# A change to a kernel

A Trainium2 kernel in raw Bass. Each change is traced through the code before it is run; then its result is given, and at the end why.

## The inputs

From the reference program:

~~~python
D_MODEL = 1024
BATCH = 1
SEQ = 1024
DEPTH = 1
DEC_BATCH = 8
DEC_SEQ = 8
PAST_LEN = 1024
PAGE_SIZE = 128
N_HEADS = 16
HEAD_DIM = 64
N_KV_HEADS = 4
GQA_GROUP = N_HEADS // N_KV_HEADS
WINDOW = 128
ATTN_BLOCK = WINDOW
Q_DIM = N_HEADS * HEAD_DIM
KV_DIM = N_KV_HEADS * HEAD_DIM
N_BUCKETS = 32
MAX_EXACT = N_BUCKETS // 2
MAX_DISTANCE = 128
D_CONV = D_MODEL
CONV_WIDTH = 31
N_GROUPS = 4
EXPERTS_PER_GROUP = 8
N_EXPERTS = N_GROUPS * EXPERTS_PER_GROUP
TOP_K = 2
D_EXPERT = 256
MOE_BLOCK = 128
EPS = 1e-6
IN_DIM = 2 * D_CONV + Q_DIM + 2 * KV_DIM + 2 * D_MODEL
SPLITS = [D_CONV, 2 * D_CONV, 2 * D_CONV + Q_DIM, 2 * D_CONV + Q_DIM + KV_DIM,
          2 * D_CONV + Q_DIM + 2 * KV_DIM, 2 * D_CONV + Q_DIM + 2 * KV_DIM + D_MODEL]
kernel_name = "hybrid_conformer_swa_hmoe_step"
_drawn_inputs = setup_inputs
def setup_inputs(seed: int = 0) -> dict:
    key = jax.random.key(seed)
    ks = jax.random.split(key, 28)
    def nrm(k, shape, scale):
        return jax.random.normal(k, shape, jnp.float32) * scale
    return {
        "x_prompt": nrm(ks[0], (BATCH, SEQ, D_MODEL), 1.0),
        "x_sample": nrm(ks[1], (DEC_BATCH, DEC_SEQ, D_MODEL), 1.0),
        "state_conv": nrm(ks[2], (DEC_BATCH, CONV_WIDTH - 1, D_CONV), 0.5),
        "cache_k": nrm(ks[3], (DEC_BATCH, WINDOW, N_KV_HEADS, HEAD_DIM), 1.0),
        "cache_v": nrm(ks[4], (DEC_BATCH, WINDOW, N_KV_HEADS, HEAD_DIM), 1.0),
        "norm_attn_g": 1.0 + nrm(ks[5], (D_MODEL,), 0.05),
        "w_in": nrm(ks[6], (D_MODEL, IN_DIM), D_MODEL ** -0.5),
        "q_norm_g": 1.0 + nrm(ks[7], (HEAD_DIM,), 0.05),
        "k_norm_g": 1.0 + nrm(ks[8], (HEAD_DIM,), 0.05),
        "rel_bias": nrm(ks[9], (N_BUCKETS, N_HEADS), 0.5),
        "attn_sinks": nrm(ks[10], (N_HEADS,), 0.5),
        "w_dw": nrm(ks[11], (CONV_WIDTH, D_CONV), CONV_WIDTH ** -0.5),
        "b_dw": nrm(ks[12], (D_CONV,), 0.02),
        "conv_ln_g": 1.0 + nrm(ks[13], (D_CONV,), 0.05),
        "conv_ln_b": nrm(ks[14], (D_CONV,), 0.02),
        "w_conv_out": nrm(ks[15], (D_CONV, D_MODEL), D_CONV ** -0.5),
        "b_conv_out": nrm(ks[16], (D_MODEL,), 0.02),
        "w_attn_out": nrm(ks[17], (Q_DIM, D_MODEL), Q_DIM ** -0.5),
        "w_out": nrm(ks[18], (D_MODEL, D_MODEL), D_MODEL ** -0.5),
        "norm_ffn_g": 1.0 + nrm(ks[19], (D_MODEL,), 0.05),
        "w_grp": nrm(ks[20], (D_MODEL, N_GROUPS), D_MODEL ** -0.5),
        "b_grp": nrm(ks[21], (N_GROUPS,), 0.01),
        "w_router": nrm(ks[22], (D_MODEL, N_EXPERTS), D_MODEL ** -0.5),
        "b_router": nrm(ks[23], (N_EXPERTS,), 0.01),
        "w_gate": nrm(ks[24], (N_EXPERTS, D_MODEL, D_EXPERT), D_MODEL ** -0.5),
        "w_up": nrm(ks[25], (N_EXPERTS, D_MODEL, D_EXPERT), D_MODEL ** -0.5),
        "w_down": nrm(ks[26], (N_EXPERTS, D_EXPERT, D_MODEL), D_EXPERT ** -0.5),
    }
def setup_inputs(seed=0):
    import zlib
    import numpy as np
    out = dict(_drawn_inputs(seed))
    spreads = {}
    factors = {'q_norm_g': 2.931,
     'attn_sinks': 7.774,
     'conv_ln_b': 3.376,
     'b_grp': 23.667,
     'b_router': 2.704}
    for name, (base, spread) in spreads.items():
        noise = np.random.default_rng([zlib.crc32(name.encode()), seed]).standard_normal(out[name].shape)
        drawn = base * np.exp(spread * noise) if base else spread * noise
        out[name] = jnp.asarray(drawn.astype(out[name].dtype))
    for name, factor in factors.items():
        out[name] = (out[name] * factor).astype(out[name].dtype)
    return out
~~~

## The kernel

This version passes the check below. Parts that the changes do not touch are left out, as marked.

~~~python
from contextlib import ExitStack
import numpy as np
import concourse.bass as bass
from concourse import mybir
F32 = mybir.dt.float32
F16 = mybir.dt.float16
I32 = mybir.dt.int32
U32 = mybir.dt.uint32
ALU = mybir.AluOpType
ACT = mybir.ActivationFunctionType
AX = mybir.AxisListType
ds = bass.ds
P = 128
D = 1024
KC = D // P
SEQ = 1024
# ... lines 17 to 21 left out
THIRD = 364
TM = 3 * THIRD
TS = NSEQ * DSEQ
# ... lines 25 to 28 left out
KVW = NKV * HD
# ... lines 30 to 35 left out
TAPS = 31
# ... lines 37 to 49 left out
EPS = 1e-6
# ... lines 51 to 63 left out
def attention_phase(nc, sem, g, A):
    with ExitStack() as c:
        def sb(name, shape, dt):
            return c.enter_context(nc.sbuf_tensor(name, shape, dt))
# ... lines 68 to 87 left out
        sq = sb("a_sq", [P, D + KVW], F32)
# ... lines 89 to 122 left out
        w_high, w_low, sum_done, mean_done, rstd_done, xg_done, xT_done, x_high, xT_free = (
            sem("n_" + n) for n in ("w_high", "w_low", "sum", "mean", "rstd", "xg", "xT", "high", "xT_free"))
# ... lines 125 to 157 left out
        def _(sp):
# ... lines 159 to 167 left out
            sp.dma_start(g.ident[:], A["c_ident"]).then_inc(id_ld, 16)
# ... lines 169 to 201 left out
        def _(pool):
            def x_root(t):
                pool.wait_ge(mean_done, t + 1)
                pool.tensor_tensor(x_rstd[:, t:t + 1], x_ms[:, t:t + 1], g.neg_half[:, 0:1], ALU.pow).then_inc(rstd_done, 1)
            pool.memset(g.neg_half[:], -0.5).then_inc(half_done, 1)
# ... lines 207 to 213 left out
            pool.dma_start(A["dist_dram"].rearrange("(c h) r -> h c r", h=NH),
                           by_dist[:].unsqueeze(1).to_broadcast([NH, COPIES, RW])).then_inc(dist_st, 16)
            def root(t):
                pool.wait_ge(ms_done, t + 1)
                pool.wait_ge(k2_done, t)
                pool.tensor_tensor(rs[:], ms[:], g.neg_half[:, 0:NH + NKV], ALU.pow).then_inc(rs_done, 1)
# ... lines 220 to 249 left out
        def _(act):
# ... lines 251 to 255 left out
            def w_cut(k):
                act.wait_ge(w_ld[k % 4], 16 * (k // 4 + 1))
                act.activation(w_h[:, k], w_in[k % 4], ACT.Copy, scale=S_W).then_inc(w_high, 1)
            def x_turned(t):
                act.wait_ge(xT_done, t + 1)
                act.activation(g.xnT_h[:, :, t * P:(t + 1) * P], psT[:], ACT.Copy, scale=S_X).then_inc(x_high, 1)
# ... lines 262 to 269 left out
            def squares(t):
# ... lines 271 to 273 left out
                act.activation(sq[:, 0:KVW], slot(qkv, t)[:, 0:KVW], ACT.Square).then_inc(sq_done, 1)
            def turned(dst, use):
                act.wait_ge(T_done, use + 1)
                act.activation(dst, psT[:], ACT.Copy, scale=S_X).then_inc(T_high, 1)
            def split_qkv(t):
                act.wait_ge(T_done, use_q(t) + 1)
                act.activation(qT_h[:], psT[:], ACT.Copy, scale=gq64[:, 0:1]).then_inc(T_high, 1)
                act.wait_ge(kT_done, t + 1)
                act.wait_ge(o_done, 4 * t)
                for half in range(2):
                    r = slice(half * HD, (half + 1) * HD)
                    dst = kz_h[r, ds(t % 2, 1), half].rearrange("p a k n -> p (a k) n")
                    act.activation(dst, psO[r], ACT.Copy, scale=S_X).then_inc(kv_high, 1)
                act.activation(slot(v_h, t), slot(qkv, t)[:, D + KVW:QKVW], ACT.Copy, scale=S_X).then_inc(kv_high, 1)
# ... lines 288 to 329 left out
            def turned_p(t, grp, first):
# ... lines 331 to 334 left out
                act.activation(pT_h[:, grp % 2, 0:n], psT[:, 0:n], ACT.Copy, scale=S_X).then_inc(T_high, 1)
# ... lines 336 to 361 left out
        def _(dve):
            dve.memset(kz_h[:], 0.0).then_inc(setup_done, 1)
            dve.memset(kz_l[:], 0.0).then_inc(setup_done, 1)
            def x_scale(t):
                dve.wait_ge(sum_done, t + 1)
                dve.tensor_scalar(x_ms[:, t:t + 1], x_ss[:, t:t + 1], 1.0 / D, EPS, ALU.mult, ALU.add).then_inc(mean_done, 1)
# ... lines 368 to 370 left out
            def w_rest(k):
                dve.wait_ge(w_high, k + 1)
                dve.scalar_tensor_tensor(w_l[:, k], w_in[k % 4], S_W, w_h[:, k], op0=ALU.mult,
                                         op1=ALU.subtract).then_inc(w_low, 1)
            def x_low(t):
                dve.wait_ge(x_high, t + 1)
                dve.scalar_tensor_tensor(g.xnT_l[:, :, t * P:(t + 1) * P], psT[:], S_X, g.xnT_h[:, :, t * P:(t + 1) * P],
                                         op0=ALU.mult, op1=ALU.subtract).then_inc(xT_free, 1)
            def mean_squares(t):
                dve.wait_ge(sq_done, t + 1)
                dve.tensor_reduce(ss[:], sq[:].rearrange("p (h d) -> p h d", d=HD), AX.X, ALU.add).then_inc(ss_done, 1)
                dve.wait_ge(ss_done, t + 1)
                dve.tensor_scalar(ms[:], ss[:], 1.0 / HD, EPS, ALU.mult, ALU.add).then_inc(ms_done, 1)
            def norms(t):
                dve.wait_ge(rs_done, t + 1)
                dve.tensor_tensor(qn[:].rearrange("p (h d) -> p h d", d=HD),
                                  slot(qkv, t)[:, 0:D].rearrange("p (h d) -> p h d", d=HD),
                                  rs[:, 0:NH].unsqueeze(2).to_broadcast([P, NH, HD]), ALU.mult).then_inc(qn_done, 1)
                dve.tensor_tensor(slot(kn, t).rearrange("p (h d) -> p h d", d=HD),
                                  slot(qkv, t)[:, D:D + KVW].rearrange("p (h d) -> p h d", d=HD),
                                  rs[:, NH:].unsqueeze(2).to_broadcast([P, NKV, HD]), ALU.mult).then_inc(qn_done, 1)
                dve.wait_ge(qn_done, 2 * t + 2)
                dve.tensor_tensor(slot(kn, t).rearrange("p (h d) -> p h d", d=HD), slot(kn, t).rearrange("p (h d) -> p h d", d=HD),
                                  gk[:].unsqueeze(1).to_broadcast([P, NKV, HD]), ALU.mult).then_inc(kn_done, 1)
                dve.wait_ge(kn_done, t + 1)
                dve.tensor_scalar(k2[:], slot(kn, t).rearrange("p (h d) -> p h d", d=HD).unsqueeze(2)
                                  .to_broadcast([P, NKV, 2, HD]), 1.0, None, ALU.mult).then_inc(k2_done, 1)
            def low_turned(dst, high, use):
                dve.wait_ge(T_high, use + 1)
                dve.scalar_tensor_tensor(dst, psT[:, 0:dst.shape[1]], S_X, high, op0=ALU.mult,
                                         op1=ALU.subtract).then_inc(T_free, 1)
            def split_qkv(t):
                dve.wait_ge(T_high, use_q(t) + 1)
                dve.scalar_tensor_tensor(qT_l[:], psT[:], gq64[:, 0:1], qT_h[:], op0=ALU.mult,
                                         op1=ALU.subtract).then_inc(T_free, 1)
                dve.wait_ge(kv_high, 3 * t + 3)
                for half in range(2):
                    r = slice(half * HD, (half + 1) * HD)
                    dve.scalar_tensor_tensor(kz_l[r, ds(t % 2, 1), half].rearrange("p a k n -> p (a k) n"), psO[r], S_X,
                                             kz_h[r, ds(t % 2, 1), half].rearrange("p a k n -> p (a k) n"),
                                             op0=ALU.mult, op1=ALU.subtract).then_inc(kv_low, 1)
                dve.scalar_tensor_tensor(slot(v_l, t), slot(qkv, t)[:, D + KVW:QKVW], S_X, slot(v_h, t),
                                         op0=ALU.mult, op1=ALU.subtract).then_inc(kv_low, 1)
            def logits(t, grp, lo):
# ... lines 415 to 425 left out
                dve.tensor_tensor(sk[:, s], ntop[:, s], nsink[:, grp * GQ:(grp + 1) * GQ],
                                  ALU.subtract).then_inc(sk_done, 1)
            def denominator(t, grp):
# ... lines 429 to 433 left out
                dve.reciprocal(rden[:, s], dent[:, s]).then_inc(rden_done, 1)
# ... lines 435 to 518 left out
        def _(pe):
# ... lines 520 to 577 left out
            def turn_o(t):
                pe.wait_ge(T_free, use_o(t))
                pe.wait_ge(o_norm, 4 * t)
                for k in range(KC):
                    last = pe.transpose(psT[:, k, :], o_n[:, k * P:(k + 1) * P], g.ident[:])
                last.then_inc(T_done, 1)
            def turn_p(t, grp, first):
# ... lines 585 to 587 left out
                if first:
                    for r in range(GQ):
                        last = pe.transpose(psT[:, r, :], prob[:, s, r, P:], g.ident[:])
                else:
                    for r in range(GQ):
                        for own in range(2):
                            last = pe.transpose(psT[:, 2 * r + own, :], prob[:, s, r, own * P:(own + 1) * P],
                                                g.ident[:])
# ... lines 596 to 666 left out
            for k in range(KC):
                last = pe.transpose(psT[:, k, :], o_n[:, k * P:(k + 1) * P], g.ident[:])
            last.then_inc(T_done, 1)
def conv_phase(nc, sem, g, A):
    with ExitStack() as c:
        def sb(name, shape, dt):
            return c.enter_context(nc.sbuf_tensor(name, shape, dt))
# ... lines 674 to 676 left out
        gate = g.gate
        gate_b = sb("c_gate_b", [P, TM], F32)
        region = sb("c_region", [P, 5 * TM], F32)
        glu = region[:, 0:2 * GLU_W].rearrange("p (a n) -> p a n", a=2)
        th = region[:, 2 * GLU_W:2 * GLU_W + TM]
        a_s = region[:, 2 * GLU_W + TM:2 * GLU_W + 2 * TM]
        taps = sb("c_taps", [P, KC, TAPS], F32)
        vecs = sb("c_vecs", [P, 3, KC], F32)
        halves = sb("c_halves", [P, 2, KC], F32)
        ones = sb("c_ones", [P, P], F32)
        y = g.y
        sq = g.caT[:].rearrange("p a k n -> p (a k n)").bitcast(F32).rearrange("p (k n) -> p k n", k=KC)
# ... lines 689 to 698 stand in the diff
        def take(n):
            used[0] += n
            return room[:, used[0] - n:used[0]]
        def take32(n):
            used[0] += 2 * n
            return room32[:, used[0] // 2 - n:used[0] // 2]
# ... lines 705 to 714 left out
        ps_q = psm[0:HD].rearrange("p a (b m) -> p a b m", b=NSEQ)
        ps_k = psa[0:HD, 0, 0:NKV * TS].rearrange("p (a l n) -> p a l n", a=2, l=2)
        ps_s = psm[:, :, 0:2 * SW].rearrange("p a (h n) -> p a h n", h=2)
        ps_t = psm[:].rearrange("p a (u n) -> p a u n", u=4)
        ps_n = psm[0:HS].rearrange("p a (u n) -> p a u n", u=4)
        ps_o = psm[:, 0].rearrange("p (u d) -> p u d", u=SU)
        ps_oT = psm[0:HD].rearrange("d a (r n) -> d a r n", r=GQ)
        y_odd = room32[:, 4 * SEQ + 128:6 * SEQ + 128].rearrange("p (a n) -> p a n", a=2)
        prods = room32[:, SEQ:SEQ + TAPS * TS].rearrange("p (n j) -> p n j", j=TAPS)
# ... lines 724 to 732 left out
        def sample_oT(buf, r):
            rows = slice((r % 2) * HD, (r % 2 + 1) * HD)
            return buf[rows, :, SEQ:SEQ + TS].rearrange("d (a g e) n -> d a g e n", a=2, e=2)[:, :, :, r // 2]
        def sample_oT_ps(r):
            return ps_oT[:, :, r].rearrange("d a (g n) -> d a g n", g=2)
        w_ld, w_high, w_low = sem("c_w_ld"), sem("c_w_high"), sem("c_w_low")
        taps_ld, vec_ld, hist_ld, hist_st, setup = (
            sem("c_taps"), sem("c_vec"), sem("c_hist"), sem("c_hist_st"), sem("c_setup"))
        hist_ps = sem("c_hist_ps")
        b_mm, a_mm, ga_mm, ex_mm = sem("c_b"), sem("c_a"), sem("c_ga"), sem("c_ex")
        th_done, a_out, glu_done = sem("c_th"), sem("c_aout"), sem("c_glu")
# ... lines 744 to 751 stand in the diff
        o32 = rstd[:, 0:D]
        gates = region[:, 0:4 * TM].rearrange("p (a i n) -> p a i n", a=2, i=2)
        m_bias = sb("m_bias", [P, KC], F32)
        m_conv = g.f_new[:, 0:2 * THIRD].rearrange("p (a n) -> p a n", a=2)
        m_u = gate[:, 2 * THIRD:3 * THIRD]
        m_sum = gate[:, 0:2 * THIRD].rearrange("p (a n) -> p a n", a=2)
        m_banks = (psm[:, 0, 0:THIRD], psm[:, 1, 0:THIRD], psb[:, 0, 0:THIRD], psb[:, 1, 0:THIRD])
# ... lines 759 to 762 left out
        y_sum = room32[:, SEQ + TAPS * TS:SEQ + TAPS * TS + TM]
# ... lines 764 to 775 left out
        def thirds(buf):
            return buf.rearrange("p (s n) -> p s n", s=3)
# ... lines 778 to 805 left out
        def _(pool):
            pool.wait_ge(setup, 1)
            def history(k):
# ... lines 809 to 815 left out
                pool.dma_start(glu[:, p, HIST + SEQ:].rearrange("p a (b n) -> p (a b) n", b=NSEQ)[:, :, 0:HIST],
                               A["stateT"][ds(k * P, P)]).then_inc(hist_ld, 16)
                pool.wait_ge(glu_done, 2 * k + 2)
                pool.dma_start(A["sc_prompt"][ds(k * P, P), :],
                               glu[:, p, SEQ:SEQ + HIST].rearrange("p a n -> p (a n)")).then_inc(hist_ps, 16)
                pool.dma_start(A["sc_sample"][ds(k * P, P)],
                               glu[:, p, HIST + SEQ:].rearrange("p a (b n) -> p (a b) n", b=NSEQ)
                               [:, :, DSEQ:]).then_inc(hist_st, 16)
            def add_up(k, p):
                pool.wait_ge(tap_done, NTAP * k)
                pool.sem_inc(add_go, 1)
                pool.dma_start(row(y, k - 1)[:, 0:SEQ], y_odd[:, 1 - p], accum_op=ALU.add).then_inc(odd_added, 16)
                pool.wait_ge(odd_added, 16 * k)
                if isinstance(k, int):
                    pool.dma_start(y_sum, row(y, 0)).then_inc(sum_done, 16)
                else:
                    pool.wait_ge(sum_done, 16 * (k - 1))
                    pool.sem_inc(add_go, 1)
                    pool.dma_start(y_sum, row(y, k - 1), accum_op=ALU.add).then_inc(sum_done, 16)
            history(0)
            history(1)
            add_up(1, 1)
            with pool.Fori(1, KC // 2) as u:
# ... lines 839 to 844 stand in the diff
            pool.wait_ge(s_vnew_st, 16)
            by_chunk = A["gates"].rearrange("(i j) p n -> j p i n", i=2)
            pool.wait_ge(ga_st, 16 * KC)
            pool.wait_ge(u_done, KC)
            for j in range(KC):
                pool.wait_ge(v_st, 16 * (j + 1))
# ... lines 851 to 854 left out
        def _(act):
            def cut(n, pos):
                act.wait_ge(w_ld, 16 * n + 16)
                act.activation(w_h[:, pos], slot32(n).rearrange("p (k m) -> p k m", k=KC), ACT.Copy,
                               scale=S_W).then_inc(w_high, 1)
            def glu_b(k):
                act.wait_ge(b_mm, k + 1)
                act.wait_ge(glu_done, 2 * k)
                act.activation(thirds(th), psb[:, :, 0:THIRD], ACT.Tanh, scale=0.5 * UNSCALE).then_inc(th_done, 1)
            def glu_a(k):
                act.wait_ge(a_mm, k + 1)
                act.activation(thirds(a_s), psa[:, :, 0:THIRD], ACT.Copy, scale=0.5 * UNSCALE).then_inc(a_out, 1)
            def first_taps(k, p):
# ... lines 868 to 870 left out
                act.activation(row(y, k)[:, 0:SEQ], glu[:, p, 0:SEQ], ACT.Identity,
# ... lines 872 to 876 left out
                act.activation(y_odd[:, p], glu[:, p, 1:1 + SEQ], ACT.Copy,
                               scale=taps[:, ds(k, 1), 1:2].rearrange("p a b -> p (a b)")).then_inc(odd_done, 1)
            def sample_taps(k, p):
# ... lines 880 to 882 left out
                seqs = glu[:, p, HIST + SEQ:].rearrange("p (b n) -> p b n", b=NSEQ)
                for j in range(TAPS):
# ... lines 885 to 889 left out
                    else:
                        act.activation(out, seqs[:, :, j:j + DSEQ], ACT.Copy, scale=tap).then_inc(prod_done, 1)
            def gate_a_leaves(k):
                act.wait_ge(ga_mm, k + 1)
                act.wait_ge(ga_st, 16 * k)
                act.activation(thirds(gate[:]), psb[:, :, 0:THIRD], ACT.Tanh, scale=0.5 * UNSCALE).then_inc(ga_out, 1)
                act.wait_ge(ga_out, k + 1)
                act.dma_start(A["gates"][ds(k, 1)].rearrange("a p n -> (a p) n"), gate[:]).then_inc(ga_st, 16)
            def gate_b_leaves(i, bank):
                act.wait_ge(ex_mm, 2 * i + 1)
                act.wait_ge(v_st, 16 * i)
                act.activation(thirds(gate_b[:]), bank[:, :, 0:THIRD], ACT.Tanh, scale=0.5 * UNSCALE).then_inc(gb_out, 1)
# ... lines 902 to 904 left out
            def sample_operands():
                act.wait_ge(s_q_mm, 1)
                for a in range(2):
                    act.activation(s_qT_h[a * HD:(a + 1) * HD], ps_q[:, a], ACT.Copy,
                                   scale=g.gq64[0:HD, 0:1]).then_inc(s_q_high, 1)
                act.wait_ge(s_k_mm, 1)
                for a in range(2):
                    act.activation(s_kn_h[a * HD:(a + 1) * HD], ps_k[:, a], ACT.Copy, scale=S_X).then_inc(s_kn_high, 1)
                act.activation(s_kT_h, g.s_kT, ACT.Copy, scale=S_X).then_inc(s_kT_high, 1)
                cut(1, 1)
                act.activation(s_v_h, g.s_v, ACT.Copy, scale=S_X).then_inc(s_v_high, 1)
                for h in range(2):
                    act.activation(s_vn_h[:, h], g.v_s[HS * h:HS * h + HS, :], ACT.Copy, scale=S_X).then_inc(s_vn_high, 1)
# ... lines 918 to 924 left out
            def sample_probs():
                for bank in range(2):
                    act.wait_ge(s_pT_mm, bank + 1)
                    act.activation(s_pT_h[:, 4 * bank:4 * bank + 4], ps_t[:, bank], ACT.Copy, scale=S_X).then_inc(s_pT_high, 1)
            def sample_new_probs():
                for bank in range(2):
                    act.wait_ge(s_pn_mm, bank + 1)
                    act.activation(s_pn_h[:, 4 * bank:4 * bank + 4], ps_n[:, bank], ACT.Copy, scale=S_X).then_inc(s_pn_high, 1)
            def sample_out():
                act.wait_ge(s_oT_mm, 1)
                for r in range(GQ):
                    act.activation(sample_oT(g.oT_h, r), sample_oT_ps(r), ACT.Copy, scale=S_X).then_inc(s_oT_high, 1)
            def chunk(u, p, first=False):
# ... lines 938 to 947 left out
                cut(4 * k + 4, 0)
                cut(4 * k + 5, 1)
# ... lines 950 to 953 left out
                cut(4 * k + 6, 2)
                sample_taps(k, p)
                if p == 0:
                    gate_b_leaves(u, psa)
                else:
                    act.wait_ge(ex_mm, 2 * u + 2)
                cut(4 * k + 7, 3)
                if p == 1:
                    store_v(u)
            cut(0, 0)
            sample_operands()
            cut(2, 2)
            cut(3, 3)
# ... lines 967 to 970 left out
                    chunk(u, p)
            gate_b_leaves(4, psb)
            cut(36, 0)
            act.wait_ge(ex_mm, 10)
            cut(37, 1)
            store_v(4)
# ... lines 977 to 990 stand in the diff
                               bias=halves[:, 1, ds(k, 1)]).then_inc(zt, 1)
                act.activation(slot(work2, k), row(y, k), ACT.Identity, scale=vecs[:, 1, ds(k, 1)],
                               bias=vecs[:, 2, ds(k, 1)]).then_inc(zi, 1)
            def swish_high(k):
                act.wait_ge(u_done, k + 1)
                act.activation(row(g.caT_h, k), row(y, k), ACT.Copy, scale=0.5 * S_X).then_inc(hi_done, 1)
# ... lines 997 to 1002 left out
            gate_b_leaves(6, psb)
            cut(40, 0)
            for k in range(3, KC):
                swish(k)
                swish_high(k - 1)
                if k == 5:
                    store_v(6)
                    cut(41, 1)
            swish_high(KC - 1)
            gate_b_leaves(7, psb)
# ... lines 1013 to 1018 left out
            def merged_high(j, s):
                n = 3 * j + s
                act.wait_ge(m_done, n + 1)
                act.activation(g.mT_h[:, j, s * THIRD:(s + 1) * THIRD], m_sum[:, n % 2], ACT.Copy,
                               scale=0.5 * S_X).then_inc(m_hi, 1)
            def cut_out(j):
                act.wait_ge(m_o_ld, 16 * j + 16)
                act.activation(g.wo_h[:, j], o32, ACT.Copy, scale=S_W).then_inc(m_o_high, 1)
            act.wait_ge(m_b_ld, 16)
            act.wait_ge(ex_mm, 16)
            act.wait_ge(s_knew_st, 16)
            act.wait_ge(s_vnew_st, 16)
            for j in range(KC):
                merged_out(j, 0)
                if j < KC - 2:
                    cut(42 + j, (42 + j) % 4)
                merged_high(j, 0)
                merged_out(j, 1)
                cut_out(j)
                merged_high(j, 1)
                merged_out(j, 2)
                merged_high(j, 2)
        @block.vector
# ... lines 1042 to 1047 stand in the diff
                dve.wait_ge(w_high, n + 1)
                dve.scalar_tensor_tensor(w_l[:, pos], slot32(n).rearrange("p (k m) -> p k m", k=KC), S_W,
                                         w_h[:, pos], op0=ALU.mult, op1=ALU.subtract).then_inc(w_low, 1)
            def gated(i):
                dve.wait_ge(ex_mm, 2 * i + 2)
                dve.wait_ge(gb_out, i + 1)
                dve.scalar_tensor_tensor(thirds(gate_b[:]), thirds(gate_b[:]), 1.0, psa[:, :, 0:THIRD], op0=ALU.add,
                                         op1=ALU.mult).then_inc(v_out, 1)
            def chunk(k, p):
# ... lines 1057 to 1059 left out
                dve.scalar_tensor_tensor(glu[:, p, HIST:HIST + SEQ], th[:, 0:SEQ], 1.0, a_s[:, 0:SEQ],
                                         op0=ALU.add, op1=ALU.mult).then_inc(glu_done, 1)
                seqs = glu[:, p, HIST + SEQ:].rearrange("p (b n) -> p b n", b=NSEQ)
                dve.scalar_tensor_tensor(seqs[:, :, HIST:], th[:, SEQ:T].rearrange("p (b i) -> p b i", b=NSEQ), 1.0,
                                         a_s[:, SEQ:T].rearrange("p (b i) -> p b i", b=NSEQ),
                                         op0=ALU.add, op1=ALU.mult).then_inc(glu_done, 1)
            def sample_operands():
                for a in range(2):
                    rows = slice(a * HD, (a + 1) * HD)
                    dve.wait_ge(s_q_high, a + 1)
                    dve.scalar_tensor_tensor(s_qT_l[rows], ps_q[:, a], g.gq64[0:HD, 0:1], s_qT_h[rows],
                                             op0=ALU.mult, op1=ALU.subtract).then_inc(s_q_low, 1)
                dve.wait_ge(s_kn_high, 2)
                for a in range(2):
                    rows = slice(a * HD, (a + 1) * HD)
                    dve.scalar_tensor_tensor(s_kn_l[rows], ps_k[:, a], S_X, s_kn_h[rows],
                                             op0=ALU.mult, op1=ALU.subtract).then_inc(s_kn_low, 1)
                dve.wait_ge(s_kT_high, 1)
                dve.scalar_tensor_tensor(s_kT_l, g.s_kT, S_X, s_kT_h, op0=ALU.mult, op1=ALU.subtract).then_inc(s_kT_low, 1)
                low(1, 1)
                dve.wait_ge(s_v_high, 1)
                dve.scalar_tensor_tensor(s_v_l, g.s_v, S_X, s_v_h, op0=ALU.mult, op1=ALU.subtract).then_inc(s_v_low, 1)
                for h in range(2):
                    dve.wait_ge(s_vn_high, h + 1)
                    dve.scalar_tensor_tensor(s_vn_l[:, h], g.v_s[HS * h:HS * h + HS, :], S_X, s_vn_h[:, h],
                                             op0=ALU.mult, op1=ALU.subtract).then_inc(s_vn_low, 1)
            def sample_softmax():
                for grp in range(NKV):
                    dve.wait_ge(s_mm, grp + 1)
                    dve.scalar_tensor_tensor(s_p[:, 2 * grp:2 * grp + 2], ps_s[:, grp % 2], 1.0 / (S_X * S_X * 8.0),
                                             g.s_bias[:, grp:grp + 1].to_broadcast([P, 2, SW]),
# ... lines 1091 to 1095 left out
                sink_b = g.s_nsink[:].unsqueeze(2).to_broadcast([P, NKV, 2])
# ... lines 1097 to 1100 left out
                dve.tensor_tensor(s_st[:, 2].rearrange("p (g h) -> p g h", h=2),
                                  s_st[:, 1].rearrange("p (g h) -> p g h", h=2), sink_b, ALU.subtract).then_inc(s_stat, 1)
                dve.memset(y[:, :, T:TM], 0.0).then_inc(setup, 1)
                dve.wait_ge(vec_ld, 16)
                dve.tensor_scalar(halves[:], vecs[:, 1:3], 0.5, None, ALU.mult).then_inc(setup, 1)
# ... lines 1106 to 1108 left out
                dve.reciprocal(s_st[:, 6], s_st[:, 5]).then_inc(s_stat, 1)
            def sample_probs():
                for bank in range(2):
                    dve.wait_ge(s_pT_high, bank + 1)
                    dve.scalar_tensor_tensor(s_pT_l[:, 4 * bank:4 * bank + 4], ps_t[:, bank], S_X,
                                             s_pT_h[:, 4 * bank:4 * bank + 4], op0=ALU.mult,
                                             op1=ALU.subtract).then_inc(s_pT_low, 1)
            def sample_new_probs():
                for bank in range(2):
                    dve.wait_ge(s_pn_high, bank + 1)
                    dve.scalar_tensor_tensor(s_pn_l[:, 4 * bank:4 * bank + 4], ps_n[:, bank], S_X,
                                             s_pn_h[:, 4 * bank:4 * bank + 4], op0=ALU.mult,
                                             op1=ALU.subtract).then_inc(s_pn_low, 1)
            def sample_norm():
                dve.wait_ge(s_o_mm, 1)
                dve.wait_ge(s_stat, 5)
                dve.scalar_tensor_tensor(s_on, ps_o, 1.0 / (S_X * S_X),
                                         s_st[:, 6].unsqueeze(2).to_broadcast([P, SU, HD]), op0=ALU.mult,
                                         op1=ALU.mult).then_inc(s_o_norm, 1)
            def sample_out():
                dve.wait_ge(s_oT_high, GQ)
                for r in range(GQ):
                    dve.scalar_tensor_tensor(sample_oT(g.oT_l, r), sample_oT_ps(r), S_X, sample_oT(g.oT_h, r),
                                             op0=ALU.mult, op1=ALU.subtract).then_inc(s_oT_low, 1)
            def conv(k, p, u, first=False, last=False):
                seqs = glu[:, p, HIST + SEQ:].rearrange("p (b n) -> p b n", b=NSEQ)
                y_p = row(y, k)[:, 0:SEQ]
                y_s = row(y, k)[:, SEQ:T]
# ... lines 1137 to 1139 left out
                for j in range(2, TAPS):
# ... lines 1141 to 1144 left out
                    dve.scalar_tensor_tensor(y_j, glu[:, p, j:j + SEQ], tap, y_j, op0=ALU.mult,
# ... lines 1146 to 1148 left out
                    if j == (19 if first else 12):
                        low(4 * k + 6, 2)
# ... lines 1151 to 1154 left out
                    if j == (27 if first else 22):
                        low(4 * k + 7, 3)
# ... lines 1157 to 1159 left out
                    dve.wait_ge(tap_done, NTAP * k + TAPS - 2)
                    dve.tensor_tensor(y_p, y_p, y_odd[:, p], ALU.add).then_inc(last_done, 1)
            low(0, 0)
            sample_operands()
            low(2, 2)
            low(3, 3)
# ... lines 1166 to 1172 stand in the diff
            low(5, 1)
            conv(0, 0, 0, True)
            chunk(1, 1)
            low(8, 0)
            low(9, 1)
            conv(1, 1, 0)
            def pair_of_chunks(u, last=False):
                for p in range(2):
                    k = 2 * u + p
                    chunk(k, p)
                    low(4 * k + 4, 0)
                    low(4 * k + 5, 1)
                    conv(k, p, u, last=last and p == 1)
            with dve.Fori(1, KC // 2 - 1) as u:
                pair_of_chunks(u)
            pair_of_chunks(KC // 2 - 1, True)
            low(36, 0)
# ... lines 1190 to 1214 stand in the diff
                dve.scalar_tensor_tensor(row(y, k), slot(work, k), 1.0, slot(work2, k), op0=ALU.add,
                                         op1=ALU.mult).then_inc(u_done, 1)
            def swish_low(k):
                dve.wait_ge(hi_done, k + 1)
                dve.scalar_tensor_tensor(row(g.caT_l, k), row(y, k), 0.5 * S_X, row(g.caT_h, k), op0=ALU.mult,
# ... lines 1220 to 1226 stand in the diff
            for k in range(KC):
                swish_sum(k)
# ... lines 1229 to 1236 stand in the diff
                    gated(6)
                if k == 5:
                    low(41, 1)
            gated(7)
            dve.wait_ge(lo_done, KC)
            dve.memset(g.mT_h[:, :, TM:TP], 0.0).then_inc(m_lo, 1)
            dve.memset(g.mT_l[:, :, TM:TP], 0.0).then_inc(m_lo, 1)
            def low_out(j):
                dve.wait_ge(m_o_high, j + 1)
                dve.scalar_tensor_tensor(g.wo_l[:, j], o32, S_W, g.wo_h[:, j], op0=ALU.mult,
                                         op1=ALU.subtract).then_inc(m_o_low, 1)
            def merged_sum(j, s):
# ... lines 1249 to 1252 left out
                dve.scalar_tensor_tensor(m_u, gates[:, j % 2, 0, s * THIRD:(s + 1) * THIRD], 1.0, m_conv[:, n % 2],
                                         op0=ALU.add, op1=ALU.mult).then_inc(m_u_done, 1)
                dve.wait_ge(m_u_done, n + 1)
                dve.scalar_tensor_tensor(m_sum[:, n % 2], gates[:, j % 2, 1, s * THIRD:(s + 1) * THIRD], UNSCALE,
                                         m_u, op0=ALU.mult, op1=ALU.add).then_inc(m_done, 1)
            def merged_low(j, s):
                n = 3 * j + s
                dve.wait_ge(m_hi, n + 1)
                dve.scalar_tensor_tensor(g.mT_l[:, j, s * THIRD:(s + 1) * THIRD], m_sum[:, n % 2], 0.5 * S_X,
                                         g.mT_h[:, j, s * THIRD:(s + 1) * THIRD], op0=ALU.mult,
                                         op1=ALU.subtract).then_inc(m_lo, 1)
            for j in range(KC):
                merged_sum(j, 0)
                if j < KC - 2:
                    low(42 + j, (42 + j) % 4)
# ... lines 1268 to 1276 left out
        def _(pe):
            def product(n, pos, out, done, by_col, some=(0, 1, 2)):
                pe.wait_ge(w_low, n + W32)
                for s in some:
                    cols = slice(s * THIRD, (s + 1) * THIRD)
                    for k in range(KC):
                        last = mm3(pe, out[:, s, 0:THIRD], (w_h[:, pos, k], w_l[:, pos, k]),
                                   (by_col[0][:, k, cols], by_col[1][:, k, cols]), k == 0, k == KC - 1)
                if 2 in some:
                    last.then_inc(done, 1)
            xn, o = (g.xnT_h, g.xnT_l), (g.oT_h, g.oT_l)
            def mean():
                pe.wait_ge(sum_done, 16 * (KC - 1))
                pe.wait_ge(tap_done, NTAP * KC)
                pe.wait_ge(last_done, 1)
                for n in range(2):
# ... lines 1293 to 1300 stand in the diff
                for h in range(NH):
                    out = ps_q[:, h // 8].rearrange("d b (h i) -> d b h i", h=8)[:, :, h % 8]
                    last = pe.transpose(out, g.q_s[0:TS, h * HD:(h + 1) * HD], g.ident[0:TS, 0:TS])
                last.then_inc(s_q_mm, 1)
                for grp in range(NKV):
                    last = pe.transpose(ps_k[:, grp // 2, grp % 2], g.k_s[0:TS, grp * HD:(grp + 1) * HD], g.ident[0:TS, 0:TS])
                last.then_inc(s_k_mm, 1)
# ... lines 1308 to 1326 left out
            def sample_turn_probs():
                pe.wait_ge(s_exp, SU)
                for bank in range(2):
                    for i in range(4):
                        last = pe.transpose(ps_t[:, bank, i], s_p[:, 4 * bank + i, 0:WIN], g.ident[:])
                    last.then_inc(s_pT_mm, 1)
            def sample_turn_new():
                for bank in range(2):
                    pe.wait_ge(s_pT_low, bank + 1)
                    for i in range(4):
                        last = pe.transpose(ps_n[:, bank, i], s_p[:, 4 * bank + i, WIN:SW], g.ident[:])
# ... lines 1338 to 1352 left out
            def sample_turn_out():
                pe.wait_ge(s_o_norm, 1)
                for u in range(SU):
                    out = ps_oT[:, u // 4, :, HS * (u % 4):HS * (u % 4) + HS].rearrange("d r (b i) -> d b r i", i=DSEQ)
                    last = pe.transpose(out, s_on[:, u], g.ident[:])
                last.then_inc(s_oT_mm, 1)
            def first_chunk():
                sample_turn()
                product(0, 0, psb, b_mm, xn)
                sample_scores()
                product(1, 1, psa, a_mm, xn, (0, 1))
                sample_turn_probs()
                product(1, 1, psa, a_mm, xn, (2,))
                sample_turn_new()
                pe.wait_ge(th_done, 1)
                product(2, 2, psb, ga_mm, xn, (0,))
                sample_values()
                product(2, 2, psb, ga_mm, xn, (1,))
                sample_turn_out()
                product(2, 2, psb, ga_mm, xn, (2,))
                pe.wait_ge(a_out, 1)
                product(3, 3, psa, ex_mm, xn)
            def chunk(u, p, first=False):
# ... lines 1376 to 1378 left out
                product(4 * k, 0, psb, b_mm, xn)
# ... lines 1380 to 1383 left out
                product(4 * k + 1, 1, psa, a_mm, xn)
                pe.wait_ge(th_done, k + 1)
                product(4 * k + 2, 2, psb, ga_mm, xn)
# ... lines 1387 to 1389 left out
                product(4 * k + 3, 3, psa, ex_mm, o if p else xn)
            first_chunk()
            chunk(0, 1, True)
            with pe.Fori(1, KC // 2) as u:
                for p in range(2):
                    chunk(u, p)
            pe.wait_ge(ga_out, KC)
# ... lines 1397 to 1417 stand in the diff
            product(38, 2, psb, ex_mm, xn)
            pe.wait_ge(v_out, 7)
            product(39, 3, psa, ex_mm, o)
            def merged(j, s):
                n = 3 * j + s
                pos = (40 + j) % 4
# ... lines 1424 to 1429 left out
                cols = slice(s * THIRD, (s + 1) * THIRD)
# ... lines 1431 to 1439 left out
def ffn_phase(nc, sem, g, A):
    with ExitStack() as c:
        def sb(name, shape, dt):
            return c.enter_context(nc.sbuf_tensor(name, shape, dt))
# ... lines 1444 to 1491 left out
        rstd = sb("o_rstd", [P, 1], F32)
# ... lines 1493 to 1495 left out
        ones = sb("r_ones", [P, P], F16)
# ... lines 1497 to 1507 left out
        both = sb("r_both", [P, TT, NE], F16)
# ... lines 1509 to 1540 left out
        mm, h_done, sum_done, mean_done, rstd_done, hn_done, hn_st, h_st = (
            sem("o_" + n) for n in ("mm", "h", "sum", "mean", "rstd", "hn", "hn_st", "h_st"))
# ... lines 1543 to 1651 left out
        def _(pool):
            def root(t):
                pool.wait_ge(mean_done, t + 1)
                pool.wait_ge(hn_done, t)
                pool.tensor_tensor(rstd[:], ms[:], g.neg_half[:, 0:1], ALU.pow).then_inc(rstd_done, 1)
# ... lines 1657 to 1732 left out
        def _(act):
            def turned(t):
                act.wait_ge(T_done, t + 1)
                act.wait_ge(l_mm, t)
                act.activation(hnT_h, psT[:], ACT.Copy, scale=S_X).then_inc(T_high, 1)
# ... lines 1738 to 1749 left out
            def cut(load, p, half):
                f, need = load
                act.wait_ge(gu_ld[f][half], need)
                act.activation(gu_h[:, p, halves[half]], gu32[f][:, halves[half]], ACT.Copy,
                               scale=S_W).then_inc(gu_high[half], 1)
            def cut_down(load, p):
                f, need = load
                act.wait_ge(d_ld[f], need)
                act.activation(d_h[:, p], d32[f], ACT.Copy, scale=S_W).then_inc(d_high, 1)
            def rows(b, p):
                act.wait_ge(xT_done, b + 1)
                act.activation(xT_h[:, p], psT[:], ACT.Copy, scale=S_X).then_inc(xT_high, 1)
            def gate(b, p):
# ... lines 1763 to 1765 left out
            def hidden(b):
                act.wait_ge(hT_done, b + 1)
                act.wait_ge(y_mm, b)
                act.activation(hT_h, psX, ACT.Copy, scale=0.5 * UNSCALE * UNSCALE * S_H).then_inc(hT_high, 1)
            def result(b, p, u, first=False):
# ... lines 1771 to 1773 left out
                act.activation(y_o[:, p], psY, ACT.Copy, scale=weight(b)).then_inc(y_out, 1)
# ... lines 1775 to 1786 left out
            act.activation(r_h[:], r32, ACT.Copy, scale=S_W).then_inc(r_cut, 1)
            for t in range(TT):
# ... lines 1789 to 1791 left out
                if t == TT - 1:
                    act.activation(xg.rearrange("p a (m n) -> p (a m) n", n=P), g.ident[:].unsqueeze(1).to_broadcast([P, 2 * KC, P]),
                                   ACT.Copy, scale=0.0).then_inc(xg_zero, 1)
# ... lines 1795 to 1832 left out
        def _(dve):
# ... lines 1834 to 1843 left out
            def mean(t):
                dve.wait_ge(sum_done, t + 1)
                dve.tensor_scalar(ms[:], ss[:], 1.0 / D, EPS, ALU.mult, ALU.add).then_inc(mean_done, 1)
# ... lines 1847 to 1850 left out
            def turned(t):
                dve.wait_ge(T_high, t + 1)
                dve.scalar_tensor_tensor(hnT_l, psT[:], S_X, hnT_h, op0=ALU.mult, op1=ALU.subtract).then_inc(T_low, 1)
# ... lines 1854 to 1856 left out
            def pick(a, b):
# ... lines 1858 to 1862 left out
                dve.tensor_tensor(gex[:, a:b], lg[:, a:b, 0:NG], gmx[:, a:b, 0:1].to_broadcast([P, w, NG]),
                                  ALU.subtract).then_inc(gexp, 1)
# ... lines 1865 to 1876 left out
                dve.tensor_tensor(ratio[:, a:b], emx[:, a:b, 1], emx[:, a:b, 0], ALU.subtract).then_inc(eexp, 1)
# ... lines 1878 to 1985 left out
            def low(b, load, p, half):
                dve.wait_ge(gu_high[half], b + 1)
                dve.scalar_tensor_tensor(gu_l[:, p, halves[half]], gu32[load[0]][:, halves[half]], S_W,
                                         gu_h[:, p, halves[half]], op0=ALU.mult,
                                         op1=ALU.subtract).then_inc(gu_low[half], 1)
            def low_down(b, load, p):
                dve.wait_ge(d_high, b + 1)
                dve.scalar_tensor_tensor(d_l[:, p], d32[load[0]], S_W, d_h[:, p], op0=ALU.mult,
                                         op1=ALU.subtract).then_inc(d_low, 1)
            def rows(b, p):
                dve.wait_ge(xT_high, b + 1)
                dve.scalar_tensor_tensor(xT_l[:, p], psT[:], S_X, xT_h[:, p], op0=ALU.mult,
                                         op1=ALU.subtract).then_inc(xT_low, 1)
            def gate(b, p):
# ... lines 2000 to 2004 left out
            def hidden(b):
                dve.wait_ge(hT_high, b + 1)
                dve.scalar_tensor_tensor(hT_l, psX, 0.5 * UNSCALE * UNSCALE * S_H, hT_h, op0=ALU.mult,
                                         op1=ALU.subtract).then_inc(hT_low, 1)
# ... lines 2009 to 2020 left out
            dve.scalar_tensor_tensor(r_l[:], r32, S_W, r_h[:], op0=ALU.mult, op1=ALU.subtract).then_inc(r_cut, 1)
# ... lines 2022 to 2233 left out
        def sb(name, shape, dt, ctx=c):
            return ctx.enter_context(nc.sbuf_tensor(name, shape, dt))
        held = []
        def sem(name):
            held.append(nc.alloc_semaphore(name=name))
            return held[-1]
# ... lines 2240 to 2243 left out
        g.ident = sb("ident", [P, P], F32)
        g.neg_half = sb("neg_half", [P, NH + NKV], F32)
# ... lines 2246 to 2346 left out
~~~

## The check

Each version is built for the chip and then run in the instruction-level simulator with its race detector on. The run must end, and the outputs must be finite and agree with the reference within bounds. A version can fail by a data race, a semaphore race, a deadlock, NaN or inf, wrong values, a read of memory that it has not written, or a refusal by the build. The simulator fills memory that was never written with NaN and refuses most reads of bytes that still belong to an earlier tile.

## Change 1, to the kernel above

~~~diff
--- before.py
+++ after.py
@@ -689,10 +689,14 @@
         work = region[:, 0:2 * TM].rearrange("p (a n) -> p a n", a=2)
         work2 = region[:, 2 * TM:4 * TM].rearrange("p (a n) -> p a n", a=2)
         rstd = region[:, 4 * TM:5 * TM]
-        var = gate[:]
+        NC = (TM + P - 1) // P
+        token_var = sb("c_token_var", [P, NC], F32)
+        token_rstd = sb("c_token_rstd", [P, NC], F32)
         psb = c.enter_context(nc.psum_tensor("c_psb", [P, 3, 512], F32))
         psa = c.enter_context(nc.psum_tensor("c_psa", [P, 3, 512], F32))
         psm = c.enter_context(nc.psum_tensor("c_psm", [P, 2, 512], F32))
+        psb_mean, psb_rstd = (psb[:, i, THIRD:THIRD + TM - SEQ] for i in (0, 2))
+        psb_var = psb[:, 1, THIRD:THIRD + NC]
         room = g.caT[:].rearrange("p a k n -> p (a k n)")
         room32 = room.bitcast(F32)
         used = [0]
@@ -744,8 +748,9 @@
         tap_done = sem("c_tap")
         ga_out, ga_st, gb_out, v_out, v_st = (
             sem("c_ga_out"), sem("c_ga_st"), sem("c_gb_out"), sem("c_v_out"), sem("c_v_st"))
-        mean_mm, cent, sqd, var_mm, v_done, sq_root, r_done = (
-            sem("c_mean"), sem("c_cent"), sem("c_sqd"), sem("c_var"), sem("c_var_out"), sem("c_root"), sem("c_r"))
+        mean_mm, cent, sqd, added, var_mm, v_done, root_done, spread_mm, r_done = (
+            sem("c_mean"), sem("c_cent"), sem("c_sqd"), sem("c_added"), sem("c_var"), sem("c_var_out"), sem("c_root"),
+            sem("c_spread"), sem("c_r"))
         z_done, zt, zi, u_done, hi_done, lo_done = (
             sem("c_z"), sem("c_zt"), sem("c_zi"), sem("c_u"), sem("c_hi"), sem("c_lo"))
         block = c.enter_context(nc.Block())
@@ -839,6 +844,8 @@
                 for p in range(2):
                     history(2 * u + p)
                     add_up(2 * u + p, p)
+            pool.wait_ge(v_done, 2)
+            pool.tensor_tensor(token_rstd[:], token_var[:], g.neg_half[:, 0:NC], ALU.pow).then_inc(root_done, 1)
             pool.wait_ge(hist_st, 16 * KC)
             pool.wait_ge(hist_ps, 16 * KC)
             pool.wait_ge(s_knew_st, 16)
@@ -977,14 +984,15 @@
             for k in range(KC):
                 act.wait_ge(cent, 2 * k + 2)
                 act.activation(sq[:, k], y[:, k], ACT.Square).then_inc(sqd, 1)
-            gate_b_leaves(5, psa)
+            gate_b_leaves(5, psb)
             cut(38, 2)
+            act.wait_ge(ex_mm, 12)
+            cut(39, 3)
             act.wait_ge(hist_st, 16 * KC)
             act.wait_ge(hist_ps, 16 * KC)
-            act.wait_ge(v_done, 1)
-            act.activation(rstd, var, ACT.Sqrt).then_inc(sq_root, 1)
-            act.wait_ge(ex_mm, 12)
-            cut(39, 3)
+            act.wait_ge(spread_mm, 1)
+            act.activation(rstd[:, 0:SEQ].rearrange("p (s n) -> p s n", s=2), psm[:], ACT.Copy).then_inc(r_done, 1)
+            act.activation(rstd[:, SEQ:TM], psb_rstd, ACT.Copy).then_inc(r_done, 1)
             def swish(k):
                 act.wait_ge(z_done, k + 1)
                 act.activation(slot(work, k), row(y, k), ACT.Tanh, scale=halves[:, 0, ds(k, 1)],
@@ -1042,6 +1050,7 @@
         def _(dve):
             dve.memset(glu[:, :, 0:HIST], 0.0).then_inc(setup, 1)
             dve.memset(ones[:], 1.0 / D).then_inc(setup, 1)
+            dve.memset(token_var[:], 1.0).then_inc(setup, 1)
             dve.sem_inc(w_low, W32 - 1)
             dve.tensor_scalar(g.s_nsink[:], g.s_nsink[:], -1.0, None, ALU.mult).then_inc(s_sink, 1)
             def low(n, pos):
@@ -1166,7 +1175,7 @@
             sample_softmax()
             sample_probs()
             dve.wait_ge(taps_ld, 16)
-            dve.wait_ge(setup, 4)
+            dve.wait_ge(setup, 5)
             chunk(0, 0)
             low(4, 0)
             sample_new_probs()
@@ -1190,25 +1199,28 @@
             gated(4)
             low(37, 1)
             dve.wait_ge(mean_mm, 1)
-            for k in range(KC):
+            def centred(k):
                 prompt = y[:, k, 0:SEQ].rearrange("p (s n) -> p s n", s=2)
                 dve.tensor_tensor(prompt, prompt, psm[:], ALU.subtract).then_inc(cent, 1)
-                dve.tensor_tensor(y[:, k, SEQ:TM], y[:, k, SEQ:TM], psb[:, 0, 0:TM - SEQ], ALU.subtract).then_inc(cent, 1)
+                dve.tensor_tensor(y[:, k, SEQ:TM], y[:, k, SEQ:TM], psb_mean, ALU.subtract).then_inc(cent, 1)
+            def add_square(k):
+                dve.wait_ge(sqd, k + 1)
+                if k > 1:
+                    dve.wait_ge(added, k - 1)
+                dve.tensor_tensor(sq[:, 0], sq[:, 0], sq[:, k], ALU.add).then_inc(added, 1)
+            for k in range(KC):
+                centred(k)
+                if k > 1:
+                    add_square(k - 1)
+            add_square(KC - 1)
             low(38, 2)
             dve.wait_ge(var_mm, 1)
-            dve.wait_ge(ga_st, 16 * KC)
-            dve.tensor_scalar(thirds(var), psb[:, :, 0:THIRD], EPS, None, ALU.add).then_inc(v_done, 1)
-            dve.wait_ge(sq_root, 1)
-            dve.reciprocal(rstd, rstd).then_inc(r_done, 1)
-            dve.wait_ge(r_done, 1)
-            dve.tensor_tensor(var, var, rstd, ALU.mult).then_inc(r_done, 1)
+            dve.wait_ge(setup, 5)
+            dve.tensor_scalar(token_var[:, 0:NC - 1], psb_var[:, 0:NC - 1], EPS, None, ALU.add).then_inc(v_done, 1)
+            dve.tensor_scalar(token_var[0:TM - SEQ, NC - 1:NC], psb_var[0:TM - SEQ, NC - 1:NC], EPS, None,
+                              ALU.add).then_inc(v_done, 1)
+            low(39, 3)
             dve.wait_ge(r_done, 2)
-            dve.tensor_tensor(var, var, rstd, ALU.mult).then_inc(r_done, 1)
-            dve.wait_ge(r_done, 3)
-            dve.tensor_scalar(var, var, -0.5, 1.5, ALU.mult, ALU.add).then_inc(r_done, 1)
-            dve.wait_ge(r_done, 4)
-            dve.tensor_tensor(rstd, rstd, var, ALU.mult).then_inc(r_done, 1)
-            dve.wait_ge(r_done, 5)
             def swish_sum(k):
                 dve.wait_ge(zi, k + 1)
                 dve.wait_ge(zt, k + 1)
@@ -1220,7 +1232,6 @@
                                          op1=ALU.subtract).then_inc(lo_done, 1)
             def scale(k):
                 dve.tensor_tensor(row(y, k), row(y, k), rstd, ALU.mult).then_inc(z_done, 1)
-            dve.wait_ge(sqd, KC)
             scale(0)
             gated(5)
             scale(1)
@@ -1229,8 +1240,6 @@
                 if k < KC - 2:
                     scale(k + 2)
                 swish_low(k)
-                if k == 0:
-                    low(39, 3)
                 if k == 2:
                     low(40, 0)
                 if k == 3:
@@ -1293,8 +1302,22 @@
                     cols = slice(n * 512, (n + 1) * 512)
                     pe.matmul(psm[:, n], ones[:], y_sum[:, cols], start=True, stop=False)
                     pe.matmul(psm[:, n], ones[:], y[:, KC - 1, cols], start=False, stop=True)
-                pe.matmul(psb[:, 0, 0:TM - SEQ], ones[:], y_sum[:, SEQ:TM], start=True, stop=False)
-                pe.matmul(psb[:, 0, 0:TM - SEQ], ones[:], y[:, KC - 1, SEQ:TM], start=False, stop=True).then_inc(mean_mm, 1)
+                pe.matmul(psb_mean, ones[:], y_sum[:, SEQ:TM], start=True, stop=False)
+                pe.matmul(psb_mean, ones[:], y[:, KC - 1, SEQ:TM], start=False, stop=True).then_inc(mean_mm, 1)
+            def variance():
+                pe.wait_ge(added, KC - 1)
+                for t in range(NC):
+                    n = min(P, TM - t * P)
+                    last = pe.matmul(psb_var[0:n, t:t + 1], sq[:, 0, t * P:t * P + n], ones[:, 0:1], start=True, stop=True)
+                last.then_inc(var_mm, 1)
+            def spread():
+                pe.wait_ge(root_done, 1)
+                pe.wait_ge(cent, 2 * KC)
+                for t in range(NC):
+                    n = min(P, TM - t * P)
+                    out = psm[:, t // 4, t % 4 * P:t % 4 * P + P] if t < NC - 1 else psb_rstd
+                    last = pe.matmul(out, token_rstd[:, t:t + 1].to_broadcast([P, P]), g.ident[:, 0:n], start=True, stop=True)
+                last.then_inc(spread_mm, 1)
             def half(j):
                 return slice(HD * (j // 2), HD * (j // 2) + HD)
             def sample_turn():
@@ -1397,21 +1420,16 @@
             product(32, 0, psb, ex_mm, xn)
             pe.wait_ge(v_out, 4)
             product(33, 1, psa, ex_mm, o)
+            mean()
             pe.wait_ge(gb_out, 5)
-            mean()
+            product(34, 2, psb, ex_mm, xn)
             pe.wait_ge(v_out, 5)
-            product(34, 2, psa, ex_mm, xn)
-            pe.wait_ge(cent, 2 * KC)
-            for k in range(KC):
-                pe.wait_ge(sqd, k + 1)
-                for s in range(3):
-                    last = pe.matmul(psb[:, s, 0:THIRD], ones[:], sq[:, k, s * THIRD:(s + 1) * THIRD],
-                                     start=k == 0, stop=k == KC - 1)
-            last.then_inc(var_mm, 1)
+            product(35, 3, psa, ex_mm, o)
+            variance()
             pe.wait_ge(gb_out, 6)
-            product(35, 3, psa, ex_mm, o)
-            pe.wait_ge(v_done, 1)
-            product(36, 0, psb, ex_mm, xn)
+            product(36, 0, psb, ex_mm, xn, (0,))
+            spread()
+            product(36, 0, psb, ex_mm, xn, (1, 2))
             pe.wait_ge(v_out, 6)
             product(37, 1, psa, ex_mm, o)
             pe.wait_ge(gb_out, 7)
~~~

### Trace

1. The diff, hunk by hunk.
- Allocation: `var` goes. `NC = (1092+127)//128 = 9`; `token_var` and `token_rstd` are [128, 9] F32. With `TM - SEQ = 68`, `psb_mean` is psb bank 0 columns 364:432, `psb_var` bank 1 columns 364:373, `psb_rstd` bank 2 columns 364:432.
- Semaphores: `sq_root` goes; `added`, `root_done`, `spread_mm` are new.
- Pool: a pow from `token_var` into `token_rstd` after `v_done` 2.
- Act: `gate_b_leaves(5, psb)`; `cut(39, 3)` earlier; the Sqrt becomes two copies from `psm` and `psb_rstd` into `rstd`.
- Dve: memset of `token_var`; `setup` wait 5; centring interleaved with sums into `sq[:, 0]`; two reads of `psb_var`; `low(39, 3)` earlier; Newton steps and the `sqd` wait removed.
- Pe: `mean()` writes `psb_mean`; `variance()` and `spread()` are new; product 34 moves to psb; product 36 is split.

2. Standard applied to PSUM. The Trainium skill, PSUM — Partial Sum Buffer, states that two engines on one bank and quadrant at once collide, even on disjoint columns, reads against reads included. `psb[:, s]` is 512 fp32, one bank each, so the new views share banks with the products' columns 0:364.

3. Counts of `ex_mm`. The loop gives 8. Product 32 gives 9, 33 gives 10, 34 gives 11, 35 gives 12, 36 gives 13. `gate_b_leaves(i)` waits for `ex_mm` 2i+1, so call 4 reads product 32, call 5 product 34, call 6 product 36. `gated(i)` waits for 2i+2 and reads psa. The bank arguments agree with the new assignment.

4. Does `mean()` write bank 0 while act reads it? The new pe order is `product(33, ...)`, `mean()`, `pe.wait_ge(gb_out, 5)`. `gate_b_leaves(4, psb)` reads `psb[:, :, 0:THIRD]`, bank 0 included, and raises `gb_out` to 5; that wait now follows `mean()`. An indirect order has to be tested. Product 33 waits for `w_low` at `33 + W32`. Dve adds `W32 - 1` at the start and one per `low`, so that value needs 34 calls of `low`. The calls are `low(0)` to `low(3)`, then 4k+4 to 4k+7 for k = 0 to 7, which reaches `low(35)`; the 34th is `low(33)`, in chunk 7. It precedes `gate_b_leaves(4)` on act and gives no order. The waits of `mean()` (`sum_done`, `tap_done`, `last_done`) come from work before `low(36, 0)`. `v_out` 4 is `gated(3)`, which needs only `gb_out` 4. Nothing printed makes `mean()` wait for act's read of bank 0. In time, all of product 33 lies between, so an overlap is unlikely, but no semaphore excludes it. The bytes differ: 364:432 against 0:364.

5. Does centring collide with product 34? Dve waits for `mean_mm` 1, then runs `centred(0)` to `centred(7)`, each reading `psb_mean` in bank 0, partitions 0 to 127. Pe, after `mean()`, waits for `gb_out` 5 and, in `product(34, 2, psb, ...)`, for `w_low` at `34 + W32`, met by `low(34)` in chunk 7. It then writes `psb[:, 0, 0:364]` first, with s = 0 and eight `mm3` groups. The old line `pe.wait_ge(cent, 2 * KC)` stood before the psb writes; it now appears only in `spread()`. Both engines are released by the end of `mean()`, and no wait separates them. Pe writes bank 0 while dve reads bank 0: an unordered pair on every schedule, and one that overlaps in time.

6. The same reads against act. `gate_b_leaves(5, psb)` follows the squares, the last of which waited for `cent` 16. That pair is ordered.

7. Does `variance()` meet act in bank 1? It waits for `added` 7 and writes `psb_var`. `added` 7 needs `sqd` 8, act's last square. Act's next activation is the Tanh of `gate_b_leaves(5, psb)`, which reads banks 0 to 2, and `pe.wait_ge(gb_out, 6)` comes after `variance()`. Both start from about the same event, so this is a second unordered pair. Dve's `psb_var` reads follow `low(38, 2)`, which needs `cut(38, 2)`, issued after that Tanh on act; no printed act wait lies between the two.

8. The split of product 36. The `(0,)` part writes bank 0 while dve reads bank 1, which is clean. `spread()` waits for `root_done`, which follows `v_done` 2, so the s = 1 part is ordered after the `psb_var` reads. `spread()` then writes `psb_rstd` in bank 2 and raises `spread_mm`. Act copies `psm`, then reads `psb_rstd`, while pe runs s = 1 and then s = 2 of product 36 into bank 2 with no wait on `r_done`. This third pair is probably apart in time, since s = 1 is long, yet it is unordered.

9. Semaphore `added`. k = 2 runs `add_square(1)`: `sqd` 2, `added` becomes 1. k = 3 runs `add_square(2)`, waiting for `added` 1. The last, `add_square(7)`, waits for `sqd` 8 and `added` 6 and gives 7, which is `KC - 1`. The `sqd` 8 wait also covers the removed wait before `scale(0)`.

10. Semaphore `setup`. Dve increments: `glu`, `ones`, `token_var`, `y` pad, `halves`, five in all, matching the wait of 5. `pool.wait_ge(setup, 1)` is unchanged, and the `glu` memset is still first.

11. Values and operands. Each variance matmul takes `sq[:, 0, t*128:t*128+n]` as the stationary operand and `ones[:, 0:1]` of 1/D, giving [n, 1]; t = 8 has n = 68. Each is its own start-and-stop group, and a start clears bits, not data, so earlier columns survive. Rows 68 to 127 of column 8 of `token_var` hold the memset's 1.0, so the pow reads written bytes. `neg_half` has 20 columns, enough for 9. In `spread()`, out[m, n] equals `token_rstd[n, t]`, the right broadcast. Whether a step-0 stationary operand is accepted, the Trainium skill does not say.

12. Deadlock and overlays. `cut(39, 3)` needs `ex_mm` 12 from product 35, which needs `v_out` 5 from `gated(4)`, before centring. `low(39, 3)` follows `v_done` 2 and precedes the `r_done` wait, so there is no cycle. Pool reaches the pow after its loop, before the `u_done` wait. The writes to `rstd` keep the `hist_st` and `hist_ps` waits. The loads that feed `w_ld` are left out.

13. Weighing. Arithmetic, counts and liveness close. What remains is three or four same-bank pairs on disjoint columns with no ordering. First in program order is `mean()` against `gate_b_leaves(4)`, which is possible; the firmest is product 34 writing bank 0 during the `psb_mean` reads, with no `cent` wait. The placement of the split shows care over banks only for bank 1. A pass needs the detector to judge PSUM by bytes alone. The forecast is a data race by PSUM bank conflict.

Verdict before the run: it fails with a data race (chance of passing: 40 in 100).

### Result

The version failed with a data race.

~~~text
PsumBankConflict: PSUM bank conflict (core 0): PE WRITE(c_psb) and the earlier Activation READ(c_psb) both use PSUM bank 0, partitions 0-31, and nothing orders them: the earlier instruction is Activation instruction #669 and engine PE is only synchronized with Activation instructions through #667.
Prior Instruction I-3521 : ACT Activation wait:S[c_v_st]>=64 out=[dt.float32@c_gate_b_set:[[1092, 128], [1, 1092]]] in=[dt.float32@c_psb_set:[[1536, 128], [512, 3], [1, 364]], 0, 0.00006103515625, 0] func=ActivationFunctionType.Tanh  update:S[c_gb_out]++1
Current Instruction I-7049 :  PE Matmult out=[dt.float32@c_psb_set+364:[[1536, 128], [1, 68]]] in=[dt.float32@caT_set+4032:[[8736, 128], [1, 68]], dt.float32@c_ones_set:[[128, 128], [1, 128]]] start_tensor_calc=True stop_tensor_calc=False tile_size=(128, 128) tile_position=(0, 0) 
~~~

## Trying a fix

Step 4 found it: `c_v_st`>=64 marks `gate_b_leaves(4, psb)`, and `c_psb_set+364`, 68 columns, marks `psb_mean` in `mean()`. The moved `gb_out` 5 wait must precede `mean()`. The pairs of steps 5, 7 and 8 need waits on `cent`, `gb_out` 6 and `r_done`.

~~~diff
--- before.py
+++ after.py
@@ -1421,14 +1421,17 @@
             pe.wait_ge(v_out, 4)
             product(33, 1, psa, ex_mm, o)
+            pe.wait_ge(gb_out, 5)
             mean()
-            pe.wait_ge(gb_out, 5)
+            pe.wait_ge(cent, 2 * KC)
             product(34, 2, psb, ex_mm, xn)
             pe.wait_ge(v_out, 5)
             product(35, 3, psa, ex_mm, o)
+            pe.wait_ge(gb_out, 6)
             variance()
-            pe.wait_ge(gb_out, 6)
             product(36, 0, psb, ex_mm, xn, (0,))
             spread()
-            product(36, 0, psb, ex_mm, xn, (1, 2))
+            product(36, 0, psb, ex_mm, xn, (1,))
+            pe.wait_ge(r_done, 2)
+            product(36, 0, psb, ex_mm, xn, (2,))
             pe.wait_ge(v_out, 6)
             product(37, 1, psa, ex_mm, o)
~~~

Each shared bank now changes hands after a wait: `gb_out` 5 and 6 for act's Tanh reads, `cent` 16 for the `psb_mean` reads, `r_done` 2 for the `psb_rstd` copy. No cycle shows: `cent` needs `mean_mm` and act's squares, `gb_out` 6 needs product 34, and `r_done` needs `spread_mm` and product 35. The main risks are the left-out weight loads behind `cut(39, 3)`, and the build's view of the step-0 stationary operand. A pass is likely. Chance of passing: 80 in 100.

The patched version passed the check.

The pass confirms that the four waits together satisfy the race detector and leave the build, liveness and values sound; the patched version was not run on a chip. It cures the fault: every wait orders an access that the change had left unordered in a shared bank. Given up are `mean()` and `variance()` beside act's Tanh reads, product 34 beside centring and the last third of product 36 beside the `psb_rstd` copy. The s = 1 and s = 2 parts of product 34 write banks 1 and 2, which centring does not read, yet they wait too. No run tested one of the four waits alone.

## Why change 1 failed

The deciding rule comes from the Trainium skill, PSUM — Partial Sum Buffer: two engines must be kept apart per bank and quadrant, even on disjoint columns. Before the change, `pe.wait_ge(gb_out, 5)` stood ahead of `mean()` and kept its write of bank 0 behind act's Tanh; the change put the wait after `mean()`. The Tanh itself increments `gb_out`, so that wait covers its read.

On a chip, an overlap raises a collision error and can corrupt the read. The Tanh waits on `v_st`, so it can start late; how often the two overlap is not run.

The trace in hindsight. Step 4 found the reported pair, and its counts hold. Step 13 put it first in program order but called it "possible" and ranked product 34 firmer; the order is missing on every schedule, and the message needs no overlap in time.

Step 4, "needs only `gb_out` 4": `gated(3)` also waits for `ex_mm` 8. Step 7, "no printed act wait lies between": `cut` waits for `w_ld`, though not for `gb_out`. Step 5, "one that overlaps in time": no run shows it, and dve's centring waits not for `mean()` alone but also comes after `gated(4)` and `low(37, 1)`.

Steps 4 and 7 rested on left-out lines: the call of `gated(3)` and lines 902 to 904, which follow the Tanh of `gate_b_leaves`.

Settled: between two engines the detector judges PSUM by bank and partitions, not by columns, and with the patched version the build accepted the broadcast stationary operand of step 11. The pairs of steps 5, 7 and 8 were not run to a report.

To carry over. When a change moves a matmul across a wait, or places a small result in spare columns of a PSUM bank in use, list the other engines' accesses to that bank in the same 32-partition quadrants and find the semaphores, direct or through other engines, that order each pair. Any pair left unordered is a fault, however far apart in time it looks.
